# A change to a kernel

A Trainium2 kernel in raw Bass. Each change is traced through the code before it is run; then its result is given, and at the end why.

## The inputs

From the reference program:

~~~python
D_MODEL = 1024
BATCH = 1
SEQ = 512
DEPTH = 2
CHUNK = 64
N_MIXERS = 2
N_A = (DEPTH + 1) // 2
N_B = DEPTH // 2
D_RNN = D_MODEL
RG_BLOCKS = 4
RG_BW = D_RNN // RG_BLOCKS
CONV_W = 4
RG_C = 8.0
SB_HEADS = 16
SB_HEAD_DIM = D_MODEL // SB_HEADS
Q_BLOCK = 128
D_FF = int(math.ceil(8 * D_MODEL / 3 / 256) * 256)
RMS_EPS = 1e-6
DEPTH_2 = 1
GRID_W = 64
HEAD_DIM = 64
NA_HEADS = 8
NA_KH_MAX = 8
NA_KW = 16
NA_QBLK = 16
NA_BAND = 2 * NA_KW
NA_W = NA_HEADS * HEAD_DIM
GQA_HEADS = 8
GQA_KV_HEADS = 2
GQA_QBLK = 128
ROPE_THETA = 10000.0
GQA_Q_W = GQA_HEADS * HEAD_DIM
GQA_KV_W = GQA_KV_HEADS * HEAD_DIM
MEM_TOKENS = 256
MEM_HEADS = 4
MEM_HEAD_DIM = 128
MEM_W = MEM_HEADS * MEM_HEAD_DIM
N_BRANCH = 3
BRANCH_WIDTH = 512
GATE_W = N_BRANCH * D_MODEL
IN_W = 3 * NA_W + GQA_Q_W + 2 * GQA_KV_W + MEM_W + GATE_W
N_EXPERTS = 16
EC_CAPACITY_FACTOR = 2
D_FF_EXPERT = 1024
LN_EPS = 1e-5
DN_ALPHA = (2 * DEPTH_2) ** 0.25
DN_BETA = (8 * DEPTH_2) ** -0.25
NEG_INF = -1e30
def setup_inputs(seed=0):
    out = dict(first_inputs(seed))
    for name, value in second_inputs(seed + 1).items():
        if name != "x":
            out[name + "_2"] = value
    return out
def setup_inputs(seed=0):
    import zlib
    import numpy as np
    out = dict(_drawn_inputs(seed))
    spreads = {}
    factors = {'norm_mix_g': 2.92,
     'a_b_r': 8.0,
     'a_b_i': 8.0,
     'b_gate_2': 8.0,
     'na_rpb_2': 29.273,
     'gqa_q_gain_2': 8.0,
     'gqa_k_gain_2': 8.0,
     'ln2_b_2': 2.75}
    for name, (base, spread) in spreads.items():
        noise = np.random.default_rng([zlib.crc32(name.encode()), seed]).standard_normal(out[name].shape)
        drawn = base * np.exp(spread * noise) if base else spread * noise
        out[name] = __import__('jax').numpy.asarray(drawn.astype(out[name].dtype))
    for name, factor in factors.items():
        out[name] = (out[name] * factor).astype(out[name].dtype)
    return out
~~~

## The kernel

This version passes the check below. Parts that the changes do not touch are left out, as marked.

~~~python
import math
from collections import namedtuple
from contextlib import ExitStack
import numpy as np
import concourse.bass as bass
from concourse import mybir
F = mybir.dt.float32
R = mybir.dt.float32r
B16 = mybir.dt.bfloat16
ALU = mybir.AluOpType
ACT = mybir.ActivationFunctionType
AX = mybir.AxisListType
T = 512
D = 1024
DC = 8
FF = 2816
FH = 11
ALPHA = 2.0 ** 0.25
RMS_EPS = 1e-6
LN_EPS = 1e-5
NRAW = 6
NSPL = 3
AHEAD = 2
NE = 16
CAP = 64
# ... lines 26 to 32 stand in the diff
               ("lam", 8), ("bg", 24), ("qg", 1), ("kg", 1), ("l1g", 8), ("l1b", 8), ("l2g", 8),
               ("l2b", 8), ("eps", 2)):
    VEC[_n] = _at
    _at += _w
NVEC = _at
CST = {}
_at = 0
for _n, _w in (("ident", 128), ("ones", 128), ("bones", 128), ("anti", 128), ("tri", 128), ("nmask", 128),
# ... lines 41 to 43 left out
NCST = _at
NORMS = (("gmix", 0), ("gffn", 0), ("gmix", 8), ("gffn", 8), ("gfin", 0))
# ... lines 46 to 48 left out
class Signal:
    def __init__(self, sem, known, step=1):
        self.sem, self.known, self.step, self.n, self.at = sem, known, step, 0, {}
    def did(self, *event):
        self.n += self.step
        self.at[event] = self.n
        return self.sem, self.step
    def also(self, *event):
        self.at[event] = self.n
# ... lines 58 to 61 left out
class Order:
    def __init__(self):
        self.steps, self.units, self.groups = [], [], {}
        self.bank, self.before = {}, {}
        self.free, self.freed = list(range(8)), {}
    def add(self, *step):
        self.steps.append(step)
    def claim(self, *key):
        b = self.free.pop(0)
        self.bank[key], self.before[key] = b, self.freed.get(b)
    def release(self, key, signal, *event):
        b = self.bank[key]
        assert b not in self.free
        self.freed[b] = (signal, event)
        self.free.append(b)
# ... lines 77 to 81 left out
    def group(self, key, units, rhs, fresh=False, n=T, k0=0):
        parts = [u if isinstance(u, Part) else Part(self.unit(*u), 0, u[2], True) for u in units]
        self.groups[key] = Group(parts, sum(p.tiles for p in parts), n, rhs, fresh, k0)
        self.claim(*key)
    def tiles(self, key, k0, k1):
        g, k = self.groups[key], 0
        for p in g.units:
            a, b = max(k, k0), min(k + p.tiles, k1)
            if a < b:
                if a == k and p.first == 0:
                    self.add("split", p.u + AHEAD)
                self.add("mm", key, a, b)
            k += p.tiles
    def lin(self, key, units, rhs, fresh=False, n=T, k0=0):
        self.group(key, units, rhs, fresh, n, k0)
        self.tiles(key, 0, self.groups[key].total)
    def lin_steps(self, key, units, rhs, done, fresh=False, n=T, size=4):
        self.group(key, units, rhs, fresh, n)
        total = self.groups[key].total
        for k in range(0, total, size):
            self.tiles(key, k, min(k + size, total))
            if k + size >= total:
                done()
            yield
    def last(self, key):
        return "g", *key
def step(gen, n=1):
    for _ in range(n):
        if gen is not None:
            next(gen, None)
def finish(gen):
# ... lines 113 to 132 stand in the diff
        o.add("split", u + AHEAD)
        for p in range(2):
# ... lines 135 to 151 stand in the diff
        if last or c > 3:
            o.add("high", 1, c)
            o.add("low", 1, c)
# ... lines 155 to 186 stand in the diff
        o.lin(("out", 0, c, "last"), [Part(u, 2 * c, 2, c == 3)], "y", fresh=c == 0, k0=6)
        out(c, True)
    for c in range(4, DC):
        o.lin(("out", 0, c), [("wout", (c,), 8)], "y")
        out(c, False)
def rest(o, n):
    o.claim("rs", n)
    o.add("rest", n)
    o.release(("rs", n), "root", "rs", n)
def add_x(o, key, c, mul=1.0):
    o.add("add_x", key, c, mul)
    o.release(key, "xup", *key)
def ffn_order(o, layer, norm):
    for half in range(2):
        for f in range(FH):
            i = half * FH + f
            o.lin(("g", layer, i), [("wg", (layer, i), 8)], "h", fresh=i == 0)
# ... lines 204 to 217 left out
def sb_order(o):
# ... lines 219 to 252 left out
    at = [o.freed.get(b) for b in range(6)]
# ... lines 254 to 273 left out
        o.freed[b] = ("soft", ("t", DC - 1, b // 3))
    o.only(0, 1, 2, 3, 4, 5, 6, 7)
    for c in range(DC):
        key = ("out", 1, c)
# ... lines 278 to 287 left out
def mixer2_order(o):
# ... lines 289 to 296 left out
    gates = set()
# ... lines 298 to 302 left out
        o.bank[key], o.before[key] = b, obank[b]
# ... lines 304 to 309 left out
    def gate(g, d, size=4):
        def done():
            o.add("gate2", g, d)
            o.release(("gate", g, d), "scaled", "gate", g, d)
        gates.add((g, d))
        yield from o.lin_steps(("gate", g, d), [("w2", (22 + 8 * g + d,), 8)], "h", done, size=size)
# ... lines 316 to 321 left out
        yield from o.lin_steps(("br", g, d), [("wbr", (g, d), 4)], ("yp", g), done, fresh=d == 0, size=size)
# ... lines 323 to 492 left out
    def gqa_work():
        br = branches(2, 2)
# ... lines 495 to 501 left out
    def na_work():
        br = branches(1, 2)
# ... lines 504 to 516 left out
        o.freed[b] = obank[b]
# ... lines 518 to 532 left out
def experts_order(o, us):
# ... lines 534 to 543 left out
    def turned(tb):
# ... lines 545 to 675 left out
def program(nc, I, OUT, plan, stop=None):
    o = whole_order()
    S = {}
    with ExitStack() as ctx:
        def sb(name, shape, dt=F, cx=None):
            return (cx or ctx).enter_context(nc.sbuf_tensor(name, shape, dt))
        def signal(name, step=1):
            S[name] = Signal(ctx.enter_context(nc.semaphore("s_" + name)), plan[name] if plan is not None else None, step)
            return S[name]
        PS = ctx.enter_context(nc.psum_tensor("PS", [128, 8, 512], F))
        X = sb("X", [128, DC, T])
        V = sb("V", [128, NVEC])
        C = sb("C", [128, NCST])
        LC = sb("LC", [128, 16])
        WRT = sb("WRT", [128, DC, NE])
        AF = sb("AF", [128, 4 * NE])
        PO = sb("PO", [128, 4 * NE])
        SM = sb("SM", [128, 16])
# ... lines 694 to 698 left out
        SA = sb("SA", [128, T], F, dense)
        HH = sb("HH", [128, DC, T], R, dense)
        HL = sb("HL", [128, DC, T], R, dense)
# ... lines 702 to 704 left out
        GX = sb("GX", [128, 2, T], F, dense)
        ph = ExitStack()
        pa = ExitStack()
        S0 = sb("S0", [128, DC, T], F, pa)
# ... lines 709 to 711 left out
        XB = [sb(f"XB{i}", [128, T + 4], F, ph) for i in range(2)]
        XC = [sb(f"XC{i}", [128, T], F, ph) for i in range(4)]
        XCH = [sb(f"XCH{i}", [128, T], R, ph) for i in range(4)]
        XCL = [sb(f"XCL{i}", [128, T], R, ph) for i in range(4)]
        GG = [sb(f"GG{i}", [128, T], F, ph) for i in range(2)]
        RI = [sb(f"RI{i}", [128, 2, T], F, ph) for i in range(2)]
        pa = ExitStack()
        ON = sb("ON", [128, 128], F, pa)
        WM = sb("WM", [128, T], R, pa)
        pa.close()
        TA = [sb(f"TA{i}", [128, 3, T], F, ph) for i in range(2)]
# ... lines 723 to 800 left out
        early += [C[:, CST["bones"]:CST["bones"] + 2048]]
# ... lines 802 to 808 left out
        SL = early + late + once
        assert CST["bones"] + 2048 <= CST["iota"] and len(early) == NEARLY and len(SL) == NRING + 2
        BN = sb("BN", [128, 4, 2, 6], F, px)
        MV = sb("MV", [128, 4, 2], F, px)
        SD = sb("SD", [128, 3, 4], F, px)
        GA = sb("GA", [128, 8], F, px)
        T8 = sb("T8", [16, 8], F, px)
# ... lines 816 to 822 stand in the diff
        d_slot = [signal(f"d_slot{i}", 16) for i in range(NRING + 2)]
# ... lines 824 to 831 stand in the diff
            return V[:, VEC[n] + i:VEC[n] + i + 1]
        def cst(n, a=0, w=128):
            return C[:, CST[n] + a:CST[n] + a + w]
        ident, ones, bones, anti = cst("ident"), cst("ones"), cst("bones"), cst("anti")
        MF = AT[:, :, :].rearrange("p a (b n) -> p (a b) n", n=256)
        MMH = YP[1][:, 0, :, :].rearrange("p a (b n) -> p (a b) n", n=256)
        MML = YP[1][:, 1, :, :].rearrange("p a (b n) -> p (a b) n", n=256)
# ... lines 839 to 842 left out
        NT = [t[:, :].rearrange("p (j n) -> p j n", n=128) for t in (ST, SA)]
        units, nu = o.units, len(o.units)
        def rows(tb, h):
            return X[:, 4 * h:4 * h + 4, 128 * tb:128 * tb + 128]
        def bank(*key):
            return PS[:, o.bank[key], :]
# ... lines 849 to 856 left out
        def freed(*key):
            name, event = o.before[key]
            return S[name](*event)
# ... lines 860 to 864 left out
        for i in range(8):
            for k in range(8):
                for e2 in range(2):
                    loads.append((I["wgu"][2 * i + e2, 128 * k:128 * k + 128, :], False))
            for k in range(4):
                for e2 in range(2):
                    loads.append((I["wdn"][2 * i + e2, 256 * k:256 * k + 256, :].rearrange("(a p) n -> p a n", p=128), True))
# ... lines 872 to 877 stand in the diff
                if name in ("wbo", "w2o") and len(idx) == 3 and isinstance(idx[2], int):
                    src = src.rearrange("c p n -> p c n")
                elif name == "wout" and isinstance(idx[0], slice):
                    src = src.rearrange("c p a n -> p c a n")
                dst = RAW[u % NRAW][:, 0:nt * 128]
                dst = (dst.rearrange("p (c a b) -> p c a b", c=4, a=2) if name == "wout" and isinstance(idx[0], slice)
                       else dst.rearrange("p (a b) -> p a b", a=nt))
                e.dma_start(dst, src).then_inc(*d_raw[u % NRAW].did(u))
            for i, (src, two) in enumerate(loads):
                j = slot(i)
                if i == 0:
                    e.wait_ge(*lin(*o.last(("br", 0, DC - 1))))
                elif i == 7:
                    e.wait_ge(*lo("g", DC - 1))
                elif i == NEARLY:
                    e.wait_ge(*lin("mix", 3))
                if i >= NRING + 2:
                    before = i - NRING - 2 if i < NEARLY + NRING + 2 else i - NRING
                    e.wait_ge(*ex("w", before // 2))
                dst = SL[j][:, :].rearrange("p (a n) -> p a n", a=2) if two else SL[j][:, :]
                e.dma_start(dst, src).then_inc(*d_slot[j].did(i))
            for c in range(DC):
                e.wait_ge(*(lnx("out", c) if c % 2 == 0 else ln("out", c)))
                e.dma_start(OUT[c], X[:, c, :]).then_inc(*d_out.did(c))
            e.wait_ge(*d_out(DC - 1))
        def pool_program(e):
            e.memset(WM[:, :].bitcast(F), 1.0).then_inc(*pool.did("warm"))
            e.memset(ON[:, :], 1.0).then_inc(*pool.did("ones"))
            for i in range(2):
                e.memset(XB[i][:, 0:4], 0.0).then_inc(*pool.did("pad", i))
# ... lines 908 to 920 stand in the diff
                        e.wait_ge(*gate("mult", n, p))
                        e.wait_ge(*pool("ix", n, p))
                        e.tensor_tensor(u, u, RI[p][:, 1, :], ALU.mult).then_inc(*pool.did("u", n, p))
                elif kind == "m2_consts":
                    e.wait_ge(*xup("d", 1, 1, DC - 1))
                    e.dma_start(MF, I["mem"]).then_inc(*d_mem.did())
                elif kind == "na_bias":
# ... lines 928 to 934 left out
                    for p in range(2):
                        for r in range(8):
                            src = bass.AP(I["rpb"].tensor, (2 * c + p) * 465 + 31 * r, [[1, 16], [31, 8], [1, 48]])
                            dst = BI[c % 2][16 * r:16 * r + 16, p, :].rearrange("i (a w) -> i a w", a=8)
                            e.dma_start(dst, src).then_inc(*d_bias[c % 2].did(c, p, r))
                elif kind == "na_mask":
# ... lines 941 to 946 left out
                    if cb == 0:
                        e.wait_ge(*gated("mask", 1))
# ... lines 949 to 954 left out
                elif kind == "x_turn":
                    tb, = a
                    e.wait_ge(*tr("xt", tb, 1))
                    e.wait_ge(*hi("xh", tb))
                    e.tensor_tensor(XL[:, tb, :], XF[:, tb, :], XH[:, tb, :].bitcast(F), ALU.subtract).then_inc(
                        *xnl.did(tb))
                elif kind == "branch" and a[0] == 1:
                    _, d = a
                    e.wait_ge(*gated("br", 1, d))
                    e.tensor_tensor(ACC[:, d, :], ACC[:, d, :], GX[:, d % 2, :], ALU.add).then_inc(*acc.did(1, d))
        def pool_norm(e, n, c):
            e.wait_ge(*sq(n, c))
            if c == 0:
                e.tensor_copy(SA[:, :], SQ[:, 0, :]).then_inc(*sa.did(n, 0))
            else:
                e.wait_ge(*sa(n, c - 1))
# ... lines 971 to 977 stand in the diff
        def act_split(e, u):
            n = units[u][2] * 128
            e.wait_ge(*d_raw[u % NRAW](u))
            if u >= NSPL:
                e.wait_ge(*lin("u", u - NSPL))
            e.activation(WH[u % NSPL][:, 0:n], RAW[u % NRAW][:, 0:n], ACT.Copy).then_inc(*whs.did("u", u))
        def act_softmax(e, key, P, Sc, k, scale, free):
            if free is not None:
                e.wait_ge(*free)
            e.wait_ge(*smax("m", *key))
            e.activation(P, Sc, ACT.Exp, bias=SM[:, 4 * k + 1:4 * k + 2], scale=scale,
                         accum_out=SM[:, 4 * k + 2:4 * k + 3]).then_inc(*prob.did(*key))
        def act_turn(e, key, dst, n):
            e.wait_ge(*tr(*key))
# ... lines 992 to 1001 stand in the diff
                    if u < nu:
# ... lines 1003 to 1054 stand in the diff
                            e.wait_ge(*lo("y", c - 2))
                        else:
                            e.wait_ge(*conv("lam"))
                        e.wait_ge(*gate("ri", n, p, 0))
                        e.activation(TA[p][:, 0, :], RI[p][:, 0, :], ACT.Exp, scale=LC[:, c:c + 1]).then_inc(
                            *gate.did("a", n, p))
                        e.activation(TA[p][:, 1, :], RI[p][:, 0, :], ACT.Tanh, scale=LC[:, 8 + c:9 + c]).then_inc(
# ... lines 1062 to 1068 stand in the diff
                        e.activation(TA[p][:, 2, :], TA[p][:, 2, :], ACT.Sqrt).then_inc(*gate.did("mult", n, p))
                elif kind == "gelu":
                    n, = a
# ... lines 1072 to 1078 stand in the diff
                        e.activation(YH[:, 2 * n + p, :], TA[p][:, 1, :], ACT.Copy).then_inc(*hi.did("y", 2 * n + p))
                elif kind == "swiglu":
                    l, half, f = a
                    z, i = f % 2, half * FH + f
                    e.wait_ge(*scaled("g", l, i))
                    e.activation(S1[l][:, z, :], G1[l][:, z, :], ACT.Silu).then_inc(*silu.did("f", l, i))
                    e.wait_ge(*mul("f", l, i))
                    e.activation(MH[l][:, f, :], U1[l][:, z, :], ACT.Copy).then_inc(*hi.did("m", l, half, f))
                elif kind == "scores":
                    c, _ = a
                    e.wait_ge(*att("sc", c))
                    for p in range(2):
                        e.activation(ZP[p][:, :], heads_bank(p)[:, 0:1280], ACT.Sigmoid, scale=-1.0).then_inc(*soft.did("pp", c, p))
# ... lines 1092 to 1094 left out
                        e.activation(ZP[p][:, :], ZP[p][:, :], ACT.Copy, scale=-1.0).then_inc(*soft.did("p", c, p))
                elif kind == "weigh":
                    c, p = a
                    e.wait_ge(*stick("e", c, p))
                    e.activation(ZP[p][:, :], ZP[p][:, :], ACT.Exp).then_inc(*soft.did("w", c, p))
                elif kind == "turn_w":
                    c, p = a
                    e.wait_ge(*tr("w", c, p))
                    e.activation(WT[p][:, :], heads_bank(p)[:, 0:1280], ACT.Copy).then_inc(*soft.did("t", c, p))
                elif kind == "heads":
                    c, = a
                    e.wait_ge(*att("val", c))
                    e.activation(OH[:, c, :], bank("val", c), ACT.Copy).then_inc(*hi.did("o", c))
                elif kind == "mem_halves":
                    e.wait_ge(*d_mem())
                    for c in range(DC):
                        e.activation(MMH[:, c, :], MF[:, c, :], ACT.Copy).then_inc(*hi.did("mem", c))
                elif kind == "gate2":
                    g, d = a
                    G = ACC[:, d, :] if g == 2 else GX[:, d % 2, :]
                    e.wait_ge(*scaled("gate", g, d))
                    e.activation(G, G, ACT.Tanh, bias=HB[:, 8 * g + d:8 * g + d + 1], scale=0.5).then_inc(*gate.did("g", g, d))
# ... lines 1117 to 1138 left out
                elif kind == "gqa_score":
# ... lines 1140 to 1142 left out
                    for y in range(2):
                        if 4 * c + u >= 2:
                            e.wait_ge(*tr("gt2", *divmod(4 * c + u - 2, 4), y))
                        e.activation(PG[2 * k + y][:, :], bank("gs", c, u, y), ACT.Exp, bias=SM[:, 8 * k + 2 + y:8 * k + 3 + y],
                                     scale=0.125, accum_out=SM[:, 8 * k + 4 + y:8 * k + 5 + y]).then_inc(
# ... lines 1148 to 1187 left out
                elif kind == "norm":
                    n, tb = a
                    e.wait_ge(*ln("shift", n, tb))
                    e.activation(XF[:, tb, 0:512], bank(("mix", "fin")[n], tb, 0), ACT.Identity,
                                 bias=SD[:, 2, tb:tb + 1], scale=SD[:, 1, tb:tb + 1]).then_inc(*lnx.did("x", n, tb))
                    if n and tb < 3:
                        e.activation(XF[:, tb, 512:1024], bank("fin", tb, 1), ACT.Identity, bias=SD[:, 2, tb:tb + 1],
                                     scale=SD[:, 1, tb:tb + 1]).then_inc(*lnx.did("x", 1, tb, 1))
# ... lines 1196 to 1222 left out
                elif kind == "y_out":
# ... lines 1224 to 1228 left out
                    e.activation(YOH[:, 512 * n:512 * n + 512], bank("y", i, n), ACT.Copy, scale=GA[:, i:i + 1]).then_inc(
                        *hi.did("y2", i, n))
                elif kind == "halves":
                    tb, = a
                    if tb == 0:
                        e.activation(IR[:, :], ident, ACT.Copy).then_inc(*hi.did("ident"))
                    for h in range(2):
                        e.wait_ge(*xup("sc", 6, tb, h))
                        e.activation(XH[:, tb, 512 * h:512 * h + 512].rearrange("p (c t) -> p c t", c=4), rows(tb, h),
                                     ACT.Copy).then_inc(*hi.did("sum", tb, h))
                elif kind == "out" and a[0] % 2 == 0:
                    c, = a
                    e.wait_ge(*tr("ot", c))
                    e.activation(X[:, c, :], bank("ot", c), ACT.Identity, bias=vec("l2b", c), scale=vec("l2g", c)).then_inc(
                        *lnx.did("out", c))
        def dve_split(e, u):
# ... lines 1245 to 1247 left out
            e.tensor_tensor(wl, raw, wh.bitcast(F), ALU.subtract).then_inc(*wlo.did("u", u))
        def dve_low(e, dst, src, high, *event):
            e.wait_ge(*hi(*event))
            e.tensor_tensor(dst, src, high.bitcast(F), ALU.subtract).then_inc(*lo.did(*event))
        def dve_scaled(e, dst, src, done, event, m=1.0, r=None):
            r = RS[:, 0:T] if r is None else r
            e.wait_ge(*lin(*done))
            if m == 1.0:
                e.tensor_tensor(dst, src, r, ALU.mult).then_inc(*scaled.did(*event))
            else:
                e.scalar_tensor_tensor(out=dst, in0=src, scalar=m, in1=r, op0=ALU.mult, op1=ALU.mult).then_inc(
                    *scaled.did(*event))
        def dve_softmax_max(e, key, Sc, k, scale):
            m, nm = SM[:, 4 * k:4 * k + 1], SM[:, 4 * k + 1:4 * k + 2]
            if Sc is not None:
                e.wait_ge(*att(*key))
                e.tensor_reduce(m, Sc, AX.X, ALU.max).then_inc(*masked.did(*key))
            e.wait_ge(*masked(*key))
            e.tensor_scalar(nm, m, -scale, None, ALU.mult).then_inc(*smax.did("m", *key))
        def dve_softmax_div(e, key, P, k):
            su, ri = SM[:, 4 * k + 2:4 * k + 3], SM[:, 4 * k + 3:4 * k + 4]
            e.wait_ge(*prob(*key))
# ... lines 1270 to 1308 stand in the diff
                            e.wait_ge(*conv(c, j + 1))
# ... lines 1310 to 1317 stand in the diff
                    e.wait_ge(*gate("lam", 2))
                    e.wait_ge(*conv("lam", 0))
                    e.scalar_tensor_tensor(out=LC[:, 0:8], in0=LC[:, 8:16], scalar=-8.0, in1=LC[:, 0:8], op0=ALU.mult,
                                           op1=ALU.add).then_inc(*conv.did("lam", 1))
                    e.wait_ge(*conv("lam", 1))
                    e.tensor_scalar(LC[:, 8:16], LC[:, 0:8], -1.0, None, ALU.mult).then_inc(*conv.did("lam"))
# ... lines 1324 to 1349 stand in the diff
                    key, c, m = a
                    e.wait_ge(*(ex(*key) if key[0] == "sc" else lin(*o.last(key))))
                    if key == ("sc", 0, c):
                        e.wait_ge(*xs("alpha", c))
                    if m == 1.0:
                        e.tensor_tensor(X[:, c, :], X[:, c, :], bank(*key), ALU.add).then_inc(*xup.did(*key))
                    else:
                        e.scalar_tensor_tensor(out=X[:, c, :], in0=bank(*key), scalar=m, in1=X[:, c, :], op0=ALU.mult,
                                               op1=ALU.add).then_inc(*xup.did(*key))
                elif kind == "swiglu":
                    l, half, f = a
                    z, i = f % 2, half * FH + f
                    dve_scaled(e, G1[l][:, z, :], bank("g", l, i), o.last(("g", l, i)), ("g", l, i))
                    dve_scaled(e, U1[l][:, z, :], bank("u", l, i), o.last(("u", l, i)), ("u", l, i))
                    e.wait_ge(*scaled("u", l, i))
                    e.wait_ge(*silu("f", l, i))
                    e.tensor_tensor(U1[l][:, z, :], U1[l][:, z, :], S1[l][:, z, :], ALU.mult).then_inc(*mul.did("f", l, i))
                    dve_low(e, ML[l][:, f, :], U1[l][:, z, :], MH[l][:, f, :], "m", l, half, f)
                elif kind == "sb_consts":
                    e.tensor_copy(IB[:, 0:128], ident).then_inc(*stick.did("ident"))
                    e.tensor_copy(IB[:, 128:256], cst("nmask")).then_inc(*stick.did("consts"))
# ... lines 1371 to 1374 left out
                elif kind == "vn":
                    c, = a
                    e.wait_ge(*tr("vn", c))
                    e.tensor_copy(VN[c % 2][:, :], bank("vn", c)).then_inc(*turned.did("vn", c))
                elif kind == "stick":
                    c, p = a
                    e.wait_ge(*soft("p", c, p))
                    for i in range(4):
                        back = ZP[p][:, OFF[3 - i]:OFF[3 - i] + WID[3 - i]][:, ::-1]
                        e.tensor_tensor_scan(back, ones[:, 0:1].to_broadcast([128, WID[3 - i]]), back, 0.0, ALU.mult,
                                             ALU.add).then_inc(*stick.did("s", c, p, i))
                elif kind == "weigh":
                    c, p = a
                    e.wait_ge(*stick("s", c, p, 3))
                    e.tensor_tensor(ZP[p][:, :], heads_bank(p)[:, 0:1280], ZP[p][:, :], ALU.subtract).then_inc(
# ... lines 1390 to 1431 left out
                elif kind == "natural":
# ... lines 1433 to 1438 left out
                    else:
                        _, c, j = key
# ... lines 1441 to 1454 left out
                    e.scalar_tensor_tensor(out=G, in0=G, scalar=1.0, in1=bank("br", g, d), op0=ALU.add,
                                           op1=ALU.mult).then_inc(*gated.did("br", g, d))
# ... lines 1457 to 1682 left out
        def pe_tiles(e, key, k0, k1):
            g, k = o.groups[key], 0
            out = bank(*key)[:, 0:g.n]
            for u, first, nt, ends in g.units:
                wh, wl = WH[u % NSPL], WL[u % NSPL]
                for t in range(nt):
                    if k0 <= k < k1:
# ... lines 1690 to 1702 left out
                        elif k == g.total - 1:
                            m.then_inc(*lin.did("g", *key))
                    k += 1
        def pe_operand(e, g, key, k):
            if g.rhs == "h":
                if g.fresh:
                    e.wait_ge(*lo("h", {"x": 0, "g": 1 + 2 * key[1], "qkv": 2, "qm": 4}[key[0]], k))
                return HH[:, k, :], HL[:, k, :]
            if g.rhs == "y":
                if g.fresh:
                    e.wait_ge(*lo("y", k))
                return YH[:, k, :], YL[:, k, :]
            if g.rhs == "o":
                if g.fresh:
                    e.wait_ge(*lo("o", k))
                return OH[:, k, :], OL[:, k, :]
            if g.rhs == "mem":
                if g.fresh:
                    e.wait_ge(*lo("mem", k))
                return MMH[:, k, :], MML[:, k, :]
            if g.rhs == "g":
                if g.fresh:
                    e.wait_ge(*lo("g", k))
                return GH[:, k, :], GL[:, k, :]
            kind, l, *half = g.rhs if len(g.rhs) > 2 else (*g.rhs, None)
            if kind == "m":
                if g.fresh:
                    e.wait_ge(*lo("m", l, half[0], k))
                return MH[l][:, k, :], ML[l][:, k, :]
            if g.fresh:
                e.wait_ge(*lo("b", 4 * l + k))
# ... lines 1734 to 1737 left out
                if j == len(parts) - 1:
                    m.then_inc(*tr.did(*key))
        def pe_program(e):
            for kind, *a in o.steps:
                if kind == "mm":
                    pe_tiles(e, *a)
                elif kind == "warm0":
                    e.wait_ge(*pool("warm"))
# ... lines 1746 to 1769 stand in the diff
                    wh, wl = WH[u % NSPL], WL[u % NSPL]
                    for p in range(2):
                        for w in range(2):
                            out = bank("ri", n, p, w)
                            if o.before["ri", n, p, w]:
                                e.wait_ge(*freed("ri", n, p, w))
                            for k in range(2):
                                m, s = (w * 2 + p) * 2 + k, 2 * (n % 2) + k
                                if p + w == 0:
                                    e.wait_ge(*lo("xc", 2 * n + k))
                                ws = slice(128 * m, 128 * m + 128)
                                e.matmul(out, wh[:, ws], XCH[s][:, :], start=k == 0, stop=False)
                                e.matmul(out, wh[:, ws], XCL[s][:, :], start=False, stop=False)
                                i = e.matmul(out, wl[:, ws], XCH[s][:, :], start=False, stop=k == 1)
                            i.then_inc(*lin.did("ri", n, p, w))
                    lin.also("u", u)
                elif kind == "m2_consts":
                    for n, (a0, w) in enumerate(((0, 512), (512, 256))):
# ... lines 1788 to 1794 left out
                        m.then_inc(*red.did("mask", n))
                elif kind == "vn":
# ... lines 1797 to 1799 left out
                    e.wait_ge(*scaled("qkv", c, 2))
                    pe_turn(e, ("vn", c), [QK[z][:, 2, 128 * j:128 * j + 128] for j in range(4)])
                elif kind == "scores":
                    c, before = a
# ... lines 1804 to 1807 left out
                    if c == 0:
                        e.wait_ge(*stick("consts"))
# ... lines 1810 to 1843 left out
                elif kind == "natural":
# ... lines 1845 to 1853 left out
                    else:
                        _, c, j = key
# ... lines 1856 to 2151 left out
def _layout(a):
    f = {k: np.asarray(v) for k, v in a.items()}
    col = lambda v: np.ascontiguousarray(v.reshape(-1, 128).T)
    vec = np.zeros((128, NVEC), np.float32)
# ... lines 2156 to 2192 left out
        "win": _tiles(f["a_w_in"][0]),
# ... lines 2194 to 2224 left out
~~~

## The check

Each version is built for the chip and then run in the instruction-level simulator with its race detector on. The run must end, and the outputs must be finite and agree with the reference within bounds. A version can fail by a data race, a semaphore race, a deadlock, NaN or inf, wrong values, a read of memory that it has not written, or a refusal by the build. The simulator fills memory that was never written with NaN and refuses most reads of bytes that still belong to an earlier tile.

## Change 1, to the kernel above

~~~diff
--- before.py
+++ after.py
@@ -26,7 +26,7 @@
 NEARLY = 10
 NRING = 15
 NGATE = 4
-NWARM = 24
+NWARM = 21
 VEC = {}
 _at = 0
 for _n, _w in (("gmix", 16), ("gffn", 16), ("gfin", 8), ("cw", 32), ("cb", 8), ("br", 8), ("bi", 8),
@@ -113,20 +113,11 @@
     for _ in gen:
         pass
 def rglru_order(o):
-    def conv(c):
-        key = ("x", c)
-        if c == 0:
-            o.claim("rs", 0)
-            o.group(key, [("win", (8,), 8)], "h", True)
-            for k in range(DC):
-                o.tiles(key, k, k + 1)
-                o.add("square_sum", k)
-            o.add("rest", 0)
-            o.release(("rs", 0), "root", "rs", 0)
-        else:
-            o.lin(key, [("win", (8 + c,), 8)], "h")
-        o.add("conv", c)
-        o.release(key, "scaled", "x", c)
+    def x(c):
+        o.lin(("x", c), [("win", (8 + c,), 8)], "h")
+    def x_scaled(c):
+        o.add("x_scaled", c)
+        o.release(("x", c), "scaled", "x", c)
     def gates(n):
         u = len(o.units)
         o.units.append(("wri", (n,), 8))
@@ -135,17 +126,21 @@
             for w in range(2):
                 o.claim("ri", n, p, w)
         o.add("gates", n, u)
+    def sigmoid(n, p, w):
+        o.add("sigmoid", n, p, w)
+        o.release(("ri", n, p, w), "gate", "ri", n, p, w)
+    def sigmoids(n):
         for p in range(2):
             for w in range(2):
-                o.release(("ri", n, p, w), "gate", "ri", n, p, w)
-    def scan_a(n):
-        for p in range(2):
-            o.lin(("gt", 2 * n + p), [("win", (2 * n + p,), 8)], "h")
-            o.add("gelu_in", n, p)
-            o.release(("gt", 2 * n + p), "scaled", "gt", 2 * n + p)
-            if p == 0:
-                o.add("decay", n)
+                sigmoid(n, p, w)
+    def gt(c):
+        o.lin(("gt", c), [("win", (c,), 8)], "h")
+    def gelu_in(c):
+        o.add("gelu_in", c // 2, c % 2)
+        o.release(("gt", c), "scaled", "gt", c)
+    def scan(n):
         o.add("gelu", n)
+        o.add("scan", n)
     def out(c, last):
         key = ("out", 0, c, "last") if last else ("out", 0, c)
         add_x(o, key, c)
@@ -155,32 +150,85 @@
     o.claim("warm0")
     o.add("warm0")
     o.release(("warm0",), "red", "warm0")
-    o.add("split", 0)
-    o.add("high", 0, 0)
-    for c in range(1, DC):
+    halves = [("win", (8, slice(None), slice(4 * i, 4 * i + 4)), 4) for i in range(2)]
+    o.group(("x", 0), halves, "h", True)
+    for c in range(DC):
         o.add("high", 0, c)
-        o.add("low", 0, c - 1)
-        if c == 4:
-            o.add("split", 1)
-    o.add("low", 0, 7)
+        o.add("low", 0, c)
+        if c < 2:
+            o.add("split", c)
+    o.tiles(("x", 0), 0, 8)
+    o.add("squares")
+    x(1)
+    rest(o, 0)
+    x(2)
     o.add("lam", 0)
-    conv(0)
+    x_scaled(0)
+    x_scaled(1)
+    o.add("taps", 0)
     o.add("lam", 1)
-    conv(1)
-    for n in range(4):
+    x(3)
+    o.add("x_high", 0)
+    o.add("taps", 1)
+    o.add("x_low", 0)
+    x_scaled(2)
+    gt(0)
+    o.add("x_high", 1)
+    o.add("x_low", 1)
+    o.add("taps", 2)
+    x_scaled(3)
+    gates(0)
+    o.add("x_high", 2)
+    o.add("x_low", 2)
+    o.add("taps", 3)
+    gelu_in(0)
+    sigmoids(0)
+    gt(1)
+    o.add("x_high", 3)
+    o.add("x_low", 3)
+    o.add("decay", 0)
+    o.add("decay_in", 0, 0)
+    o.add("decay_in", 0, 1)
+    o.add("decay_root", 0)
+    gelu_in(1)
+    for n in range(1, 4):
+        c = 2 * n + 2
         if n < 3:
-            conv(2 * n + 2)
-        if n > 0:
-            o.add("scan", n - 1)
+            x(c)
+            scan(n - 1)
+            x_scaled(c)
+            x(c + 1)
+            o.add("scan_out", n - 1)
+            o.add("taps", c)
+            gates(n)
+            o.add("x_high", c)
+            x_scaled(c + 1)
+            o.add("x_low", c)
+            sigmoid(n, 0, 0)
+            o.add("taps", c + 1)
+            for p, w in ((0, 1), (1, 0), (1, 1)):
+                sigmoid(n, p, w)
+        else:
+            gates(n)
+            scan(n - 1)
+            sigmoids(n)
+            o.add("scan_out", n - 1)
+        gt(2 * n)
         if n < 3:
-            conv(2 * n + 3)
-        gates(n)
-        if n == 2:
-            o.add("conv_low", 7)
-        scan_a(n)
-    o.add("scan", 3)
+            o.add("x_high", c + 1)
+            o.add("x_low", c + 1)
+        o.add("decay", n)
+        o.add("decay_in", n, 0)
+        gelu_in(2 * n)
+        gt(2 * n + 1)
+        o.add("decay_in", n, 1)
+        o.add("decay_root", n)
+        gelu_in(2 * n + 1)
     for c in range(4):
         o.lin(("out", 0, c), [("wout", (c, slice(None), slice(0, 6)), 6)], "y", fresh=c == 0)
+        if c == 0:
+            scan(3)
+            o.add("scan_out", 3)
         out(c, False)
     u = o.unit("wout", (slice(0, 4), slice(None), slice(6, 8)), 8)
     for c in range(4):
@@ -816,7 +864,7 @@
         IR = sb("IR", [128, 128], R, px)
         px.close()
         d_vec, d_cst, d_out = signal("d_vec", 16), signal("d_cst", 16), signal("d_out", 16)
-        d_x = [signal(f"d_x{i}", 16) for i in range(4)]
+        d_x = [signal(f"d_x{i}", 16) for i in range(DC)]
         d_raw = [signal(f"d_raw{i}", 16) for i in range(NRAW)]
         d_mem = signal("d_mem", 16)
         d_bias = [signal(f"d_bias{i}", 16) for i in range(2)]
@@ -824,8 +872,8 @@
         lin, red, att, tr, ex = (signal(n) for n in ("lin", "red", "att", "tr", "ex"))
         whs, hi, sq, root, gate, soft, prob, turn, silu, yout, xnat, lnx = (signal(n) for n in (
             "whs", "hi", "sq", "root", "gate", "soft", "prob", "turn", "silu", "yout", "xnat", "lnx"))
-        wlo, gx, lo, rsv, scaled, conv, xup, turned, stick, smax, masked, gated, roped, route, xs, mul, ln = (
-            signal(n) for n in ("wlo", "gx", "lo", "rsv", "scaled", "conv", "xup", "turned", "stick", "smax",
+        wlo, lo, rsv, scaled, conv, xup, turned, stick, smax, masked, gated, roped, route, xs, mul, ln = (
+            signal(n) for n in ("wlo", "lo", "rsv", "scaled", "conv", "xup", "turned", "stick", "smax",
                                 "masked", "gated", "roped", "route", "xs", "mul", "ln"))
         sa, pool, acc, xnl = (signal(n) for n in ("sa", "pool", "acc", "xnl"))
         def vec(n, i=0):
@@ -872,6 +920,8 @@
         def sp_program(e):
             e.dma_start(V[:, :], I["vec"]).then_inc(*d_vec.did())
             for u, (name, idx, nt) in enumerate(units):
+                if u == 2:
+                    e.wait_ge(*d_x[4]())
                 if u >= NRAW:
                     e.wait_ge(*wlo("u", u - NRAW))
                 src = I[name][idx]
@@ -908,13 +958,12 @@
             for kind, *a in o.steps:
                 if kind == "high" and a[0]:
                     pool_norm(e, *a)
-                elif kind == "gates":
-                    n, _ = a
-                    for p in range(2):
-                        e.wait_ge(*gate("ri", n, p, 1))
-                        e.tensor_tensor(RI[p][:, 1, :], RI[p][:, 1, :], XC[2 * (n % 2) + p][:, :], ALU.mult).then_inc(
-                            *pool.did("ix", n, p))
-                elif kind == "scan":
+                elif kind == "sigmoid" and a[2] == 1:
+                    n, p, _ = a
+                    e.wait_ge(*gate("ri", n, p, 1))
+                    e.tensor_tensor(RI[p][:, 1, :], RI[p][:, 1, :], XC[2 * (n % 2) + p][:, :], ALU.mult).then_inc(
+                        *pool.did("ix", n, p))
+                elif kind == "decay_root":
                     n, = a
                     for p in range(2):
                         u = TA[p][:, 2, :]
@@ -971,7 +1020,7 @@
                 e.tensor_tensor(SA[:, :], SA[:, :], SQ[:, c % 2, :], ALU.add).then_inc(*sa.did(n, c))
         def x_ready(e, n, c):
             if n == 0:
-                e.wait_ge(*d_x[c // 2]())
+                e.wait_ge(*d_x[c]())
             else:
                 e.wait_ge(*xup(*((None, ("out", 0, c) if c > 3 else ("out", 0, c, "last"), ("d", 0, 1, c), ("out", 1, c) if c % 2 else ("out", 1, c, "last"),
                                   ("d", 1, 1, c))[n])))
@@ -992,10 +1041,8 @@
             e.activation(dst, bank(*key)[:, 0:128 * n].rearrange("p (j q) -> p j q", j=n), ACT.Copy).then_inc(
                 *turn.did(*key))
         def act_program(e):
-            for i in range(4):
-                e.dma_start(X[:, 2 * i:2 * i + 2, :], I["x"][:, 2 * i:2 * i + 2, :]).then_inc(*d_x[i].did())
-            e.dma_start(C[:, :], I["cst"]).then_inc(*d_cst.did("c"))
-            e.dma_start(WRT[:, :, :], I["wrt"]).then_inc(*d_cst.did())
+            for c in range(DC):
+                e.dma_start(X[:, c, :], I["x"][:, c, :]).then_inc(*d_x[c].did())
             for kind, *a in o.steps:
                 if kind == "split":
                     u, = a
@@ -1003,52 +1050,57 @@
                         act_split(e, u)
                 elif kind == "high":
                     n, c = a
+                    name, i = NORMS[n]
                     x_ready(e, n, c)
-                    if n == 0:
-                        e.activation(S0[:, c, :], X[:, c, :], ACT.Square).then_inc(*sq.did(0, c))
-                    else:
+                    if n + c == 0:
+                        e.wait_ge(*d_vec())
+                    e.activation(HH[:, c, :], X[:, c, :], ACT.Copy, scale=vec(name, i + c)).then_inc(*hi.did("h", n, c))
+                    if n:
                         if c >= 2:
                             e.wait_ge(*sa(n, c - 2))
                         e.activation(SQ[:, c % 2, :], X[:, c, :], ACT.Square).then_inc(*sq.did(n, c))
-                    e.wait_ge(*gx(n, c))
-                    e.activation(HH[:, c, :], GX[:, c % 2, :], ACT.Copy).then_inc(*hi.did("h", n, c))
+                elif kind == "squares":
+                    e.dma_start(C[:, :], I["cst"]).then_inc(*d_cst.did("c"))
+                    e.dma_start(WRT[:, :, :], I["wrt"]).then_inc(*d_cst.did())
+                    for c in range(DC):
+                        e.activation(S0[:, c, :], X[:, c, :], ACT.Square).then_inc(*sq.did(0, c))
+                    e.activation(SM[:, 0:1], vec("eps", 0), ACT.Sqrt).then_inc(*gate.did("lam", 3))
                 elif kind == "rest":
                     n, = a
-                    if n == 0:
-                        e.wait_ge(*d_vec())
                     e.wait_ge(*red("rs", n))
                     e.activation(ST[:, :], bank("rs", n), ACT.Sqrt, bias=vec("eps", 0), scale=1.0 / D).then_inc(
                         *root.did("rs", n))
-                elif kind == "conv":
+                elif kind == "taps":
                     c, = a
-                    n, p, s = c // 2, c % 2, c % 4
+                    p, s = c % 2, c % 4
                     e.wait_ge(*scaled("x", c))
                     if c >= 4:
                         e.wait_ge(*pool("ix", c // 2 - 2, p))
                     e.activation(XC[s][:, :], XB[p][:, 4:T + 4], ACT.Identity, bias=vec("cb", c),
                                  scale=vec("cw", 24 + c)).then_inc(*gate.did("tap", c))
+                elif kind == "x_high":
+                    c, = a
+                    n, s = c // 2, c % 4
                     e.wait_ge(*conv(c))
                     if n >= 2:
                         e.wait_ge(*lin("ri", n - 2, 1, 1))
                     e.activation(XCH[s][:, :], XC[s][:, :], ACT.Copy).then_inc(*hi.did("xc", c))
                 elif kind == "lam" and a[0] == 0:
                     lam = V[:, VEC["lam"]:VEC["lam"] + 8]
-                    e.wait_ge(*d_vec())
                     e.activation(LC[:, 8:16], lam, ACT.Abs).then_inc(*gate.did("lam", 0))
                     e.wait_ge(*gate("lam", 0))
                     e.activation(LC[:, 8:16], LC[:, 8:16], ACT.Exp, scale=-1.0).then_inc(*gate.did("lam", 1))
                     e.wait_ge(*gate("lam", 1))
                     e.activation(LC[:, 8:16], LC[:, 8:16], ACT.Ln, bias=1.0).then_inc(*gate.did("lam", 2))
-                    e.activation(SM[:, 0:1], vec("eps", 0), ACT.Sqrt).then_inc(*gate.did("lam", 3))
-                elif kind == "gates":
-                    n, _ = a
-                    for p in range(2):
-                        for w in range(2):
-                            e.wait_ge(*lin("ri", n, p, w))
-                            if n:
-                                e.wait_ge(*pool("u", n - 1, p))
-                            e.activation(RI[p][:, w, :], bank("ri", n, p, w), ACT.Sigmoid,
-                                         bias=vec(("br", "bi")[w], 2 * n + p)).then_inc(*gate.did("ri", n, p, w))
+                elif kind == "sigmoid":
+                    n, p, w = a
+                    e.wait_ge(*lin("ri", n, p, w))
+                    if n:
+                        e.wait_ge(*pool("u", n - 1, p))
+                    e.activation(RI[p][:, w, :], bank("ri", n, p, w), ACT.Sigmoid,
+                                 bias=vec(("br", "bi")[w], 2 * n + p)).then_inc(*gate.did("ri", n, p, w))
+                elif kind == "decay":
+                    n, = a
                     for p in range(2):
                         c = 2 * n + p
                         if n:
@@ -1062,7 +1114,7 @@
                             *gate.did("t", n, p))
                         e.wait_ge(*gate("a", n, p))
                         e.activation(TA[p][:, 2, :], TA[p][:, 0, :], ACT.Square).then_inc(*gate.did("q", n, p))
-                elif kind == "decay":
+                elif kind == "decay_root":
                     n, = a
                     for p in range(2):
                         e.wait_ge(*conv("max", n, p))
@@ -1072,7 +1124,7 @@
                     for p in range(2):
                         e.wait_ge(*scaled("gt", 2 * n + p))
                         e.activation(GG[p][:, :], GG[p][:, :], ACT.Gelu_apprx_tanh).then_inc(*gate.did("gelu", n, p))
-                elif kind == "scan":
+                elif kind == "scan_out":
                     n, = a
                     for p in range(2):
                         e.wait_ge(*conv("y", n, p))
@@ -1270,39 +1322,39 @@
             e.reciprocal(ri, su).then_inc(*smax.did("r", *key))
             e.wait_ge(*smax("r", *key))
             e.tensor_scalar(P, P, ri, None, ALU.mult).then_inc(*smax.did("p", *key))
-        def conv_low(e, c):
-            dve_low(e, XCL[c % 4][:, :], XC[c % 4][:, :], XCH[c % 4][:, :], "xc", c)
         def dve_program(e):
             for kind, *a in o.steps:
                 if kind == "split":
                     u, = a
                     if u < nu:
                         dve_split(e, u)
-                elif kind == "high":
-                    n, c = a
-                    x_ready(e, n, c)
-                    if n + c == 0:
-                        e.wait_ge(*d_vec())
-                    if c >= 2:
-                        e.wait_ge(*lo("h", n, c - 2))
-                    name, i = NORMS[n]
-                    e.tensor_scalar(GX[:, c % 2, :], X[:, c, :], vec(name, i + c), None, ALU.mult).then_inc(*gx.did(n, c))
                 elif kind == "low":
                     n, c = a
-                    dve_low(e, HL[:, c, :], GX[:, c % 2, :], HH[:, c, :], "h", n, c)
+                    name, i = NORMS[n]
+                    e.wait_ge(*hi("h", n, c))
+                    e.scalar_tensor_tensor(out=HL[:, c, :], in0=X[:, c, :], scalar=vec(name, i + c),
+                                           in1=HH[:, c, :].bitcast(F), op0=ALU.mult, op1=ALU.subtract).then_inc(
+                        *lo.did("h", n, c))
+                elif kind == "squares":
+                    for c in range(1, DC):
+                        e.wait_ge(*sq(0, c))
+                        if c > 1:
+                            e.wait_ge(*sa(0, c - 1))
+                        e.tensor_tensor(SA[:, :], SA[:, :] if c > 1 else S0[:, 0, :], S0[:, c, :], ALU.add).then_inc(
+                            *sa.did(0, c))
                 elif kind == "rest":
                     n, = a
                     e.wait_ge(*root("rs", n))
                     e.reciprocal(RS[:, :], ST[:, :]).then_inc(*rsv.did(n))
                     e.wait_ge(*rsv(n))
-                elif kind == "conv":
+                elif kind == "x_scaled":
+                    c, = a
+                    if c < 2:
+                        e.wait_ge(*pool("pad", c))
+                    dve_scaled(e, XB[c % 2][:, 4:T + 4], bank("x", c), o.last(("x", c)), ("x", c))
+                elif kind == "taps":
                     c, = a
                     p, s = c % 2, c % 4
-                    if c < 2:
-                        e.wait_ge(*pool("pad", p))
-                    dve_scaled(e, XB[p][:, 4:T + 4], bank("x", c), o.last(("x", c)), ("x", c))
-                    if c:
-                        conv_low(e, c - 1)
                     e.wait_ge(*gate("tap", c))
                     for j in (2, 1, 0):
                         if j < 2:
@@ -1310,8 +1362,9 @@
                         e.scalar_tensor_tensor(out=XC[s][:, :], in0=XB[p][:, 1 + j:T + 1 + j], scalar=vec("cw", 8 * j + c),
                                                in1=XC[s][:, :], op0=ALU.mult, op1=ALU.add).then_inc(
                             *(conv.did(c, j) if j else conv.did(c)))
-                elif kind == "conv_low":
-                    conv_low(e, *a)
+                elif kind == "x_low":
+                    c, = a
+                    dve_low(e, XCL[c % 4][:, :], XC[c % 4][:, :], XCH[c % 4][:, :], "xc", c)
                 elif kind == "lam" and a[0] == 1:
                     lam = V[:, VEC["lam"]:VEC["lam"] + 8]
                     e.tensor_scalar(LC[:, 0:8], lam, 0.0, 8.0, ALU.min, ALU.mult).then_inc(*conv.did("lam", 0))
@@ -1324,26 +1377,27 @@
                 elif kind == "gelu_in":
                     n, p = a
                     dve_scaled(e, GG[p][:, :], bank("gt", 2 * n + p), o.last(("gt", 2 * n + p)), ("gt", 2 * n + p))
-                elif kind == "decay":
-                    n, = a
-                    for p in range(2):
-                        t, u = TA[p][:, 1, :], TA[p][:, 2, :]
-                        e.wait_ge(*gate("q", n, p))
-                        e.scalar_tensor_tensor(out=u, in0=u, scalar=1.0, in1=t, op0=ALU.add, op1=ALU.mult).then_inc(
-                            *conv.did("u", n, p))
-                    for p in range(2):
-                        u = TA[p][:, 2, :]
-                        e.wait_ge(*conv("u", n, p))
-                        e.tensor_scalar(u, u, 0.0, None, ALU.max).then_inc(*conv.did("max", n, p))
+                elif kind == "decay_in":
+                    n, p = a
+                    t, u = TA[p][:, 1, :], TA[p][:, 2, :]
+                    e.wait_ge(*gate("q", n, p))
+                    e.scalar_tensor_tensor(out=u, in0=u, scalar=1.0, in1=t, op0=ALU.add, op1=ALU.mult).then_inc(
+                        *conv.did("u", n, p))
+                    e.wait_ge(*conv("u", n, p))
+                    e.tensor_scalar(u, u, 0.0, None, ALU.max).then_inc(*conv.did("max", n, p))
                 elif kind == "scan":
                     n, = a
                     for p in range(2):
-                        at, t, u = TA[p][:, 0, :], TA[p][:, 1, :], TA[p][:, 2, :]
                         e.wait_ge(*pool("u", n, p))
-                        e.tensor_tensor_scan(t, at, u, 0.0, ALU.mult, ALU.add).then_inc(*conv.did("h", n, p))
+                        e.tensor_tensor_scan(TA[p][:, 1, :], TA[p][:, 0, :], TA[p][:, 2, :], 0.0, ALU.mult,
+                                             ALU.add).then_inc(*conv.did("h", n, p))
+                    for p in range(2):
+                        t = TA[p][:, 1, :]
                         e.wait_ge(*conv("h", n, p))
                         e.wait_ge(*gate("gelu", n, p))
                         e.tensor_tensor(t, t, GG[p][:, :], ALU.mult).then_inc(*conv.did("y", n, p))
+                elif kind == "scan_out":
+                    n, = a
                     for p in range(2):
                         dve_low(e, YL[:, 2 * n + p, :], TA[p][:, 1, :], YH[:, 2 * n + p, :], "y", 2 * n + p)
                 elif kind == "add_x":
@@ -1746,24 +1800,17 @@
                     for i in range(NWARM):
                         m = e.matmul(bank("warm0"), WM[:, 0:128], WM[:, :], start=True, stop=True)
                     m.then_inc(*red.did("warm0"))
-                elif kind == "square_sum":
-                    c, = a
-                    e.wait_ge(*sq(0, c))
-                    if c == 0:
+                elif kind == "rest":
+                    n, = a
+                    if n == 0:
                         e.wait_ge(*pool("ones"))
-                        if o.before["rs", 0]:
-                            e.wait_ge(*freed("rs", 0))
-                    m = e.matmul(bank("rs", 0), ON[:, :], S0[:, c, :], start=c == 0, stop=c == DC - 1)
-                    if c == DC - 1:
-                        m.then_inc(*red.did("rs", 0))
-                elif kind == "rest" and a[0]:
-                    n, = a
-                    if n == 1:
+                    elif n == 1:
                         e.wait_ge(*d_cst())
                     if o.before["rs", n]:
                         e.wait_ge(*freed("rs", n))
                     e.wait_ge(*sa(n, 7))
-                    e.matmul(bank("rs", n), ones, SA[:, :], start=True, stop=True).then_inc(*red.did("rs", n))
+                    e.matmul(bank("rs", n), ones if n else ON[:, :], SA[:, :], start=True, stop=True).then_inc(
+                        *red.did("rs", n))
                 elif kind == "gates":
                     n, u = a
                     e.wait_ge(*wlo("u", u))
~~~

### Trace

1. Inventory, in diff order.
- `NWARM` goes from 24 to 21.
- `rglru_order` is rewritten: `conv(c)` becomes `x`, `x_scaled`, `taps`, `x_high`, `x_low`; `gates` is split from `sigmoid`; `decay` from `decay_in` and `decay_root`; `scan` from `scan_out`. The group `("x", 0)` now has two four-tile units.
- `d_x` has 8 semaphores. `gx` is gone. SP waits `d_x[4]` before unit 2.
- Pool does `ix` in `sigmoid` and `u` in `decay_root`.
- ACT writes `HH` directly with `scale=vec`; the squares into `S0`, the `C` and `WRT` DMAs and the `SM` sqrt move to `squares`.
- DVE computes `HL` with one `scalar_tensor_tensor` and sums `S0` into `SA`, signalling `sa.did(0, c)`.
- PE drops `square_sum`; `rest` 0 is one matmul of `ON` with `SA`.

2. Units and weight slots. Units 0 and 1 are the halves of x0, then x1=2, x2=3, x3=4, gt0=5, wri0=6, gt1=7. Splits 0 and 1 are explicit, and `tiles` adds `u + AHEAD`, so 2 and 3. Split 3 reuses slot 0 and ACT waits `lin("u", 0)`. Do PE's first four tiles need anything behind split 3? They need `lo("h",0,0..3)`, and all eight `low` steps precede split 2 on DVE. No cycle. The halves select four tiles, `dst` is rearranged with `a=nt`=4, and the form matches the `wout` slice unit. The tuple units get `ends` True. The increment lines in `pe_tiles` are partly left out.

3. Norm 0. ACT at c=0 waits `d_x[0]` and `d_vec`, then writes `HH`. Copy with a per-partition scale is the form `y_out` already uses with `GA`. DVE waits `hi("h", n, c)`, which covers the arrival of `X` and `V` through ACT. The value is X·g − HH. For n≥1 ACT still has `x_ready`, so `X` is final. Could `X` be altered between `high` and `low`, now that no `GX` copy exists? For norm 1 the printed steps are adjacent; the orders for norms 2 to 4 are left out.

4. `HH` overwritten in norm 1: `x_ready` waits `xup("out",0,c)` or its `last` form, whose matmuls PE issues after all `h` groups. PE's matmuls complete in program order by the Trainium skill's TensorE page, so the reads of `HH` and `HL` are over.

5. Squares. ACT writes `S0[0..7]`. DVE at c=1 waits `sq(0,1)`, the second increment, which covers c=0 too, as ACT is strict FIFO. c=2 waits `sa(0,1)`; the last sum signals `sa(0,7)`, and PE waits it and `pool("ones")`. Both matmul operands are F. `S0` lives in a closed scope whose partners are left out. Each later writer reached from `rsv(0)`, `scaled("x",0)` or `conv("y",0,p)` is behind the sum, so moving its reader from PE to DVE loses no printed order.

6. The counter for `sa`. `Signal.did` adds to one `n` in the order in which the engine programs are traced. Pool also increments `sa` for n=1..4. Is `sa(0,1)` 1, or does it follow pool's counts? If DVE is traced first, DVE holds 1..7 and pool starts at 8. If pool is traced first, pool takes 1..32 and `sa(0,1)` becomes 33, which DVE at c=2 could never meet. The registration of the programs is left out, and definition order puts pool before DVE. This stays open. At run time pool's first increment follows `sq(1,0)`, far behind DVE's seventh, so with the first numbering no wait is ambiguous.

7. Constants. `C` and `WRT` are issued after the `high` steps; `rest` 1 waits `d_cst()`. `rest` 0 uses `ON`. `ON` and `WM` lie under `TA`; the first `TA` write waits `gate("ri",0,0,0)`, behind `lin("ri",0,0,0)`, which PE issues after the `ON` matmul. `gate` is now lam 3=1, lam 0=2, lam 1=3, lam 2=4, all on ACT in that order.

8. PSUM. warm0 takes bank 0; x0 1, x1 2, rs 3, x2 4. After those releases x3 takes 5 and gt0 6. The queue is then 7,0,3,1,2,4,5, so the `ri` banks are 7,0,3,1 and gt1 takes 2. Bank 0 carries `red("warm0")`, bank 3 `root`, bank 1 `scaled`, and PE waits `freed`. In the n=1 trip x4 takes 4 and x5 takes 5, and the gates take 6,7,0,3. The queue never empties.

9. Convolution buffers. `x_scaled(2)` writes `XB[0]` after DVE's `taps(0)`, which had waited ACT's `gate("tap",0)`. `x_scaled(3)` follows `taps(1)`; `x_scaled(5)` writes `XB[1]` after `taps(3)`; `x_scaled(6)` follows `taps(4)`. On DVE an `x_low` stands between each pair, and the `hi("xc", c)` it waits for comes from ACT after its wait on `conv(c)`. Tap 4 rewrites `XC[0]`: pool's read is covered by `pool("ix",0,0)`, and `x_low(0)` by `scaled("x",4)`. `XCH[0]` for c=4 waits `lin("ri",0,1,1)`, and `XCL[0]` follows through `hi`.

10. Gates. gates(0) needs `lo("xc",0)` and `lo("xc",1)`, both ahead on DVE. gates(1) needs 2 and 3, finished in the prologue. gates(2) needs 4 and 5: `x_low(4)` and `x_low(5)` are in trip 1. gates(3) has 6 and 7 from trip 2. Sigmoid(1,0,0) overwrites `RI[0]` after `pool("u",0,0)`, whose `mult` comes from `decay_root(0)`. No engine waits on a later step of its own stream.

11. Decay and scan. `decay(n)` waits `lo("y", c-2)` from `scan_out(n-1)`, which stands before it; both `TA` readers are finished by then. `decay_in` waits `gate("q")`, then its own `conv("u")`. `scan` waits `pool("u")`, `conv("h")` and `gate("gelu")`. `gelu_in(2)` writes `GG[0]` after the multiply that read it. At the tail, the first output group reads y tiles 0..5, finished by `scan_out(2)`; `scan(3)` comes after it, before the groups on tiles 6 and 7.

12. SP's `d_x[4]` wait is met by a DMA which ACT issues before any wait. `dve_scaled` for c<2 keeps `pool("pad", c)`. No orphan wait on `gx` or `conv_low` shows.

13. Weighing. The printed rework keeps every dependency traced. The riskiest new access is the `SA` sum on DVE; `e.wait_ge(*sa(n, 7))` on PE closes it, provided DVE's counts precede pool's. The alternative would be an immediate deadlock on `sa`, but its deciding registration is unseen. The forecast leans to a pass.

Verdict before the run: it passes the check (chance of passing: 67 in 100).

### Result

The version deadlocked.

~~~text
DeadlockException: Deadlock detected!
simulate(): machine quiescent with 44 timeline(s) still parked — deadlock:
  core 0 I-1046: parked on SemWait { wait: SyncWait { sync_type: semaphore, id: 146, ant_name: Some("s_gate"), wait_mode: sem_ge_imm, wait_value: Some(10), wait_reg: None }, receive_overhead_ns: 35 }
  core 0 I-1363: parked on SemWait { wait: SyncWait { sync_type: semaphore, id: 138, ant_name: Some("s_red"), wait_mode: sem_ge_imm, wait_value: Some(2), wait_reg: None }, receive_overhead_ns: 8 }
  core 0 I-3649: parked on SemWait { wait: SyncWait { sync_type: semaphore, id: 170, ant_name: Some("s_sa"), wait_mode: sem_ge_imm, wait_value: Some(33), wait_reg: None }, receive_overhead_ns: 7 }
  core 0 I-6635: parked on SemWait { wait: SyncWait { sync_type: semaphore, id: 170, ant_name: Some("s_sa"), wait_mode: sem_ge_imm, wait_value: Some(39), wait_reg: None }, receive_overhead_ns: 29 }
[cut]
~~~

## Trying a fix

Step 6 found this. Pool is traced first and takes `s_sa` 1 to 32, so DVE's `sa(0, 1)` is 33 and PE's `sa(0, 7)` is 39, the printed waits. `s_red` 2 is ACT's `rest` 0. The DVE sums need a counter that only DVE raises.

~~~diff
--- before.py
+++ after.py
@@ -1340,7 +1340,7 @@
                         e.wait_ge(*sq(0, c))
                         if c > 1:
-                            e.wait_ge(*sa(0, c - 1))
+                            e.wait_ge(*conv("sum", c - 1))
                         e.tensor_tensor(SA[:, :], SA[:, :] if c > 1 else S0[:, 0, :], S0[:, c, :], ALU.add).then_inc(
-                            *sa.did(0, c))
+                            *conv.did("sum", c))
                 elif kind == "rest":
                     n, = a
@@ -1809,5 +1809,5 @@
                     if o.before["rs", n]:
                         e.wait_ge(*freed("rs", n))
-                    e.wait_ge(*sa(n, 7))
+                    e.wait_ge(*(sa(n, 7) if n else conv("sum", 7)))
                     e.matmul(bank("rs", n), ones if n else ON[:, :], SA[:, :], start=True, stop=True).then_inc(
                         *red.did("rs", n))
~~~

Every printed `conv` increment is DVE's, and `squares` precedes them, so the sums take counts 1 to 7 and later events move up by seven. Pool keeps `sa` 1 to 32 for norms 1 to 4. No semaphore is added. The event names do not clash. The remaining risk is a fault hidden behind the early stop, in the left-out buffer layout or in the later norms where `low` now rereads `X`. A pass is more likely than not. Chance of passing: 83 in 100.

The patched version passed the check.

The run confirms that separate counters end the deadlock and that no second fault showed. The patched version was not run on a chip. The patch cures the fault: the sums keep their engine and order, and every value waited for can be reached. It gives up no overlap and no part of the change. The three changed lines, in two hunks, were tested only together. The printed code shows no other place to mend.

## Why change 1 failed

The deciding rule comes from the code: one `Signal` does `self.n += self.step` in tracing order, so an engine traced second gets values that count the first engine's increments, even where those come later in the run. Before the change only Pool incremented `sa`, and norm 0 was summed by PE. On a chip the value would never be reached, so the kernel would hang too (not run).

The trace in hindsight. Step 6 computed the very value, "`sa(0,1)` becomes 33, which DVE at c=2 could never meet", then left it "open", and step 13 forecast a pass "provided DVE's counts precede pool's". The favourable numbering was assumed. The printed code leans the other way, as step 6 itself noted: `pool_program` is defined before `dve_program`. The lines that register the programs are left out, and only the printed waits of 33 and 39 settle the order.

Step 10's closing "No engine waits on a later step of its own stream" overlooked that a count of 33 requires Pool increments that depend on DVE's later steps. Steps 8 and 7 hold on the banks 7,0,3,1 of the first `ri` group and on the `gate` lam counts 1 to 4. The trace named no second fault, and the passing run of the patched version showed none.

To carry over. When a change makes a second engine increment a counter object that numbers events in tracing order, compute the wait values for the order in which the programs are traced. Check that each value is reachable from increments that do not depend on that wait. Check also that every increment which a wait does not count is ordered after that wait or after the increments it counts, since otherwise it can satisfy the wait too early.
